# A change to a kernel

A Trainium2 kernel in Tile. Each change is traced through the code before it is run; then its result is given, and at the end why.

## The inputs

From the reference program:

~~~python
D_MODEL = 1024
BATCH = 1
SEQ = 2048
DEPTH = 1
CHUNK = 64
HEAD_DIM = 64
CONV_GROUPS = 8
CONV_DIM = CONV_GROUPS * HEAD_DIM
RWKV_HEADS = 8
RWKV_DIM = RWKV_HEADS * HEAD_DIM
MIX_DIM = CONV_DIM + RWKV_DIM
CONV_K = 3
DECAY_RANK = 64
ICLR_RANK = 64
GATE_RANK = 160
D_FF = 2816
RWKV_COLS = 3 * RWKV_DIM + DECAY_RANK + ICLR_RANK + GATE_RANK
IN_COLS = 3 * CONV_DIM + RWKV_COLS
RMS_EPS = 1e-6
GN_EPS = HEAD_DIM * 1e-5
kernel_name = 'hybrid_shortconv_rwkv7_convffn_block'
_drawn_inputs = setup_inputs
def setup_inputs(seed: int = 0) -> dict:
    key = jax.random.key(seed)
    ks = iter(jax.random.split(key, 32))
    nrm = lambda shape, s: jax.random.normal(next(ks), shape, jnp.float32) * s
    L = DEPTH
    return {
        'x': jax.random.normal(next(ks), (BATCH, SEQ, D_MODEL), jnp.float32),
        'pre_mix_g': 1.0 + nrm((L, D_MODEL), 0.02),
        'w_in': nrm((L, D_MODEL, IN_COLS), D_MODEL ** -0.5),
        'conv_a_w': nrm((L, CONV_K, CONV_DIM), 0.5),
        'shift_mu': jax.random.uniform(next(ks), (L, RWKV_COLS), jnp.float32),
        'w0': jax.random.uniform(next(ks), (L, RWKV_DIM), jnp.float32, -6.0, 0.0),
        'w2': nrm((L, DECAY_RANK, RWKV_DIM), 0.1),
        'a0': nrm((L, RWKV_DIM), 0.1),
        'a2': nrm((L, ICLR_RANK, RWKV_DIM), ICLR_RANK ** -0.5),
        'g2': nrm((L, GATE_RANK, RWKV_DIM), GATE_RANK ** -0.5),
        'k_k': 0.85 + nrm((L, RWKV_DIM), 0.02),
        'k_a': 1.0 + nrm((L, RWKV_DIM), 0.02),
        'r_k': nrm((L, RWKV_HEADS, HEAD_DIM), 0.1),
        'lnx_w': 1.0 + nrm((L, RWKV_DIM), 0.02),
        'lnx_b': nrm((L, RWKV_DIM), 0.01),
        'w_out': nrm((L, MIX_DIM, D_MODEL), MIX_DIM ** -0.5),
        'post_mix_g': 1.0 + nrm((L, D_MODEL), 0.02),
        'pre_ffn_g': 1.0 + nrm((L, D_MODEL), 0.02),
        'w_up': nrm((L, D_MODEL, 2 * D_FF), D_MODEL ** -0.5),
        'ffn_conv_w': nrm((L, CONV_K, 2 * D_FF), 0.5),
        'ffn_conv_b': nrm((L, 2 * D_FF), 0.01),
        'w_down': nrm((L, D_FF, D_MODEL), D_FF ** -0.5),
        'post_ffn_g': 1.0 + nrm((L, D_MODEL), 0.02),
    }
def setup_inputs(seed=0):
    import zlib
    import numpy as np
    out = dict(_drawn_inputs(seed))
    spreads = {}
    factors = {'w2': 3.252,
     'a0': 3.448,
     'k_k': 15.791,
     'k_a': 5.65,
     'lnx_w': 6.178,
     'lnx_b': 29.639,
     'post_mix_g': 3.467,
     'pre_ffn_g': 3.44,
     'ffn_conv_b': 5.976,
     'post_ffn_g': 17.191}
    for name, (base, spread) in spreads.items():
        noise = np.random.default_rng([zlib.crc32(name.encode()), seed]).standard_normal(out[name].shape)
        drawn = base * np.exp(spread * noise) if base else spread * noise
        out[name] = __import__('jax').numpy.asarray(drawn.astype(out[name].dtype))
    for name, factor in factors.items():
        out[name] = (out[name] * factor).astype(out[name].dtype)
    return out
~~~

## The kernel

This version passes the check below. Parts that the changes do not touch are left out, as marked.

~~~python
import math
from contextlib import ExitStack
import concourse.bass as bass
import concourse.tile as tile
from concourse import mybir
from concourse._compat import with_exitstack
F32 = mybir.dt.float32
F32R = mybir.dt.float32r
I32 = mybir.dt.int32
AF = mybir.ActivationFunctionType
ALU = mybir.AluOpType
PSUM = bass.MemoryType.PSUM
DRAM = bass.MemoryType.DRAM
D = 1024
SEQ = 2048
TB = 512
NB = SEQ // TB
KT = D // 128
DFF = 2816
NF = DFF // 128
NCH = TB // 64
# ... lines 22 to 27 left out
for _n, _c in (("pre_mix_g", 8), ("mu", 15), ("conv_a", 12), ("a0", 4), ("k_k", 4), ("k_a", 4),
               ("r_k", 4), ("lnx_w", 4), ("lnx_b", 4), ("post_mix_g", 8), ("pre_ffn_g", 8),
# ... lines 30 to 41 left out
class View:
    def __init__(self, tile_, path=(), box=None, frozen=False):
        self.tile, self.path, self.box, self.frozen = tile_, path, box, frozen
    def __getitem__(self, idx):
        box = self.box
        if not self.frozen:
            ix = idx if isinstance(idx, tuple) else (idx,)
            new, d = list(box), 0
            drop = []
            for i in ix:
# ... lines 52 to 54 left out
                if isinstance(i, slice):
                    a, z, _ = i.indices(hi - lo)
# ... lines 57 to 84 left out
class PlannedTile(View):
    def __init__(self, plan, pool, shape, dtype, tag, name, bufs):
        super().__init__(self, (), tuple((0, n) for n in shape))
        self.plan, self.pool, self.shape, self.dtype = plan, pool, shape, dtype
        self.tag, self.name, self.bufs = tag, name, bufs
        self.real, self.touched, self.live, self.closed = None, [], [], False
        plan.tiles.append(self)
    def get(self):
        if self.real is None:
            self.real = self.pool.tile(list(self.shape), self.dtype, tag=self.tag, name=self.name,
                                       bufs=self.bufs)
        return self.real
class PlannedPool:
    def __init__(self, plan, pool, psum, bufs):
        self.plan, self.pool, self.psum, self.bufs, self.rings = plan, pool, psum, bufs, {}
    def tile(self, shape, dtype, tag=None, name=None, bufs=None):
        bufs = bufs or self.bufs
        t = PlannedTile(self.plan, self.pool, shape, dtype, tag or name, name, bufs)
        t.psum = self.psum
        ring = self.rings.setdefault(t.tag, [])
        t.before = ring[-bufs] if len(ring) >= bufs else None
        ring.append(t)
        return t
class Plan:
    ENGINES = ("tensor", "vector", "scalar", "gpsimd", "sync")
    def __init__(self, tc):
        self.tc, self.nc, self.ops, self.tiles, self.rank = tc, tc.nc, [], [], 0
        for e in self.ENGINES:
            setattr(self, e, _Recorder(self, e))
    def pool(self, ctx, name, bufs=1, space=None):
        kw = {"space": space} if space is not None else {}
        real = ctx.enter_context(self.tc.tile_pool(name=name, bufs=bufs, **kw))
        return PlannedPool(self, real, space == PSUM, bufs)
    def record(self, engine, method, args, kw):
        i = len(self.ops)
# ... lines 120 to 122 left out
        for role, v in views:
# ... lines 124 to 128 left out
            assert not t.closed, f"{t.name} is used after its place went on"
            keep, alone = [], True
            for j, w, b in t.live:
                hit = all(lo < hi2 and lo2 < hi for (lo, hi), (lo2, hi2) in zip(box, b))
                if hit and (w or write):
                    preds.add(j)
                    alone = False
                inside = all(lo <= lo2 and hi2 <= hi for (lo, hi), (lo2, hi2) in zip(box, b))
                if not (write and inside):
                    keep.append((j, w, b))
            if alone and t.before is not None:
                preds.update(t.before.touched)
            keep.append((i, write, box))
            t.live = keep
            t.touched.append(i)
        preds.discard(i)
        self.ops.append((engine, method, args, kw, preds, self.rank, self.cost(engine, method, args, kw)))
# ... lines 146 to 152 left out
    def cost(self, engine, method, args, kw):
# ... lines 154 to 166 left out
        src = kw.get("in0", kw.get("in_", args[1] if len(args) > 1 else None))
        psum = isinstance(src, View) and src.tile.psum
# ... lines 169 to 185 left out
    def run(self):
        ops = self.ops
        n = len(ops)
        succ = [[] for _ in range(n)]
        left = [0] * n
        for i, o in enumerate(ops):
# ... lines 192 to 199 left out
        for i in range(n):
            if not left[i]:
                heapq.heappush(waiting[ops[i][0]], (0.0, ops[i][5], i))
        order = []
        while len(order) < n:
# ... lines 205 to 215 left out
            while waiting[e] and waiting[e][0][0] <= s:
                _, r, i = heapq.heappop(waiting[e])
                heapq.heappush(able[e], (r, i))
            _, i = heapq.heappop(able[e])
            busy = ops[i][6]
            free[e] = s + busy
            order.append(i)
            move = 0
            if e == "sync":
                kw = ops[i][3]
                move = 512 * self._n(kw["out"] if isinstance(kw["out"], View) else kw["in_"])
            for k in succ[i]:
                ready[k] = max(ready[k], s + busy + self.delay(e, ops[k][0], move))
                left[k] -= 1
                if not left[k]:
                    heapq.heappush(waiting[ops[k][0]], (ready[k], ops[k][5], k))
# ... lines 232 to 246 stand in the diff
    def __getattr__(self, method):
        return lambda *a, **k: self.plan.record(self.engine, method, a, k)
DEBUG = False
R_CHAIN, R_EVAC, R_PREP, R_OPERAND, R_WEIGHT, R_GEMM = range(6)
@with_exitstack
def tile_block(ctx: ExitStack, tc: tile.TileContext, x_tok, x_t, w_in, w_out, w_up, w_down,
               vecs, w2g, a2z, g2a, cst, out_t):
    nc = plan = Plan(tc)
    act = nc.scalar.activation
    dve = nc.vector
    pool_e = nc.gpsimd
# ... lines 258 to 264 stand in the diff
    nc.sync.dma_start(out=ccom, in_=cst[:, 0:NC_COMMON])
    ident = ccom[:, 0:128]
    ones = ccom[:, 128:256]
# ... lines 268 to 274 stand in the diff
        return hi, lo
    def split(src, hi, lo, lo_engine):
        act(hi, src, AF.Copy)
        lo_engine.tensor_tensor(out=lo, in0=src, in1=hi.bitcast(F32), op=ALU.subtract)
    def gemm(ps, src, nk, xs, name):
        old = plan.rank
        for k0 in range(0, nk, 4):
            n = min(4, nk - k0)
            plan.rank = R_WEIGHT
            raw = wst.tile([128, 4, 128], F32, tag="wraw", name=f"{name}_r{k0}", bufs=WB[0])
            nc.sync.dma_start(out=raw[:, 0:n, :], in_=src[:, k0:k0 + n, :])
            hi = wst.tile([128, 4, 128], F32R, tag="whi", name=f"{name}_h{k0}", bufs=WB[1])
            lo = wst.tile([128, 4, 128], F32R, tag="wlo", name=f"{name}_l{k0}", bufs=WB[1])
            split(raw[:, 0:n, :], hi[:, 0:n, :], lo[:, 0:n, :], pool_e)
            plan.rank = R_GEMM
            for k in range(n):
                wh, wl = hi[:, k, :], lo[:, k, :]
                ah, al = xs[k0 + k]
                nc.tensor.matmul(ps, wh, ah, start=(k0 + k == 0), stop=False)
                nc.tensor.matmul(ps, wh, al, start=False, stop=False)
                nc.tensor.matmul(ps, wl, ah, start=False, stop=(k0 + k == nk - 1))
        plan.rank = old
    def rsqrt(pool, xv, shape, name, negate=False, bufs=2, out=None, stg=""):
        y = out
        if y is None:
            y = pool.tile(shape, F32, tag=f"nr_y{stg}", name=f"{name}_y", bufs=bufs)
        t = pool.tile(shape, F32, tag=f"nr_t{stg}", name=f"{name}_t", bufs=bufs)
        dve.tensor_scalar(out=y.bitcast(I32), in0=xv.bitcast(I32), scalar1=-0.5,
                          scalar2=1597463007.0, op0=ALU.mult, op1=ALU.add)
        for it in range(3):
            neg = negate and it == 2
            dve.tensor_tensor(out=t, in0=y, in1=y, op=ALU.mult)
            dve.scalar_tensor_tensor(out=t, in0=t, scalar=0.5 if neg else -0.5, in1=xv,
                                     op0=ALU.mult, op1=ALU.mult)
# ... lines 309 to 331 stand in the diff
        return ps[:, 0:4]
# ... lines 333 to 339 stand in the diff
        psM = plan.pool(mctx, "psM", 1, PSUM)
        psS = plan.pool(mctx, "psS", 1, PSUM)
        psC = plan.pool(mctx, "psC", 1, PSUM)
        cm = m2.tile([128, NC_CONST - NC_COMMON], F32, name="cm")
        nc.sync.dma_start(out=cm, in_=cst[:, NC_COMMON:])
        def c_(name, n):
# ... lines 346 to 349 left out
        w2g_s = m2.tile([128, 512], F32, name="w2g_s")
        nc.sync.dma_start(out=w2g_s, in_=w2g)
        a2_s = m2.tile([128, 512], F32, name="a2_s")
        nc.sync.dma_start(out=a2_s, in_=a2z)
        g2_s = m2.tile([128, 512], F32, name="g2_s")
        nc.sync.dma_start(out=g2_s, in_=g2a)
        omm = m2.tile([128, 15], F32, name="omm")
        dve.tensor_scalar(out=omm, in0=vec[:, _V["mu"]:_V["mu"] + 15], scalar1=-1.0, scalar2=1.0,
                          op0=ALU.mult, op1=ALU.add)
        ha0 = m2.tile([128, 4], F32, name="ha0")
        dve.tensor_scalar(out=ha0, in0=vec[:, _V["a0"]:_V["a0"] + 4], scalar1=0.5, scalar2=None,
                          op0=ALU.mult)
        hka = m2.tile([128, 4], F32, name="hka")
        dve.tensor_scalar(out=hka, in0=vec[:, _V["k_a"]:_V["k_a"] + 4], scalar1=0.5, scalar2=None,
                          op0=ALU.mult)
        oka = m2.tile([128, 4], F32, name="oka")
        dve.tensor_scalar(out=oka, in0=vec[:, _V["k_a"]:_V["k_a"] + 4], scalar1=-0.5, scalar2=1.0,
                          op0=ALU.mult, op1=ALU.add)
        carry = m2.tile([128, 15], F32, name="carry")
        pool_e.memset(carry, 0.0)
        ucar = m2.tile([128, 4, 2], F32, name="ucar")
        pool_e.memset(ucar, 0.0)
        state = [m2.tile([128, 64], F32, name=f"state{p}") for p in range(4)]
# ... lines 373 to 380 stand in the diff
            def tmp(name, stg="m"):
                return m2.tile([128, TB], F32, tag=f"tmp{stg}", name=name,
                               bufs=4 if stg == "m" else 1)
            def shifted(ps, j, out, rows=slice(0, 128)):
                tq = m1.tile([128, TB + 1], F32, tag="tq", name="tq", bufs=2)
                pool_e.tensor_copy(out=tq[rows, 0:1], in_=carry[rows, j:j + 1])
                act(tq[rows, 1:TB + 1], ps[rows, :], AF.Copy, scale=v_("mu", j, rows))
                pool_e.tensor_copy(out=carry[rows, j:j + 1], in_=tq[rows, TB:TB + 1])
# ... lines 389 to 402 stand in the diff
                ss = m2.tile([128, 128], F32, tag=f"ssn{stg}", name=f"{name}s")
                if c1 is None:
                    dve.tensor_scalar(out=ss, in0=sps, scalar1=c0, scalar2=None, op0=op0)
                else:
# ... lines 407 to 413 stand in the diff
                return bc
# ... lines 415 to 421 stand in the diff
                for t, n in ((3, "k"), (7, "v"), (11, "r")):
                    w = TB + 64 if n == "v" else TB
                    q = m1.tile([128, w], F32, tag=f"q{n}", name=f"{n}{pn}", bufs=2)
                    shifted(proj(t + p, f"{n}p{pn}"), t + p, q[:, 0:TB])
                    qs.append(q)
                kq, vq, rq = qs
                pool_e.tensor_copy(out=vq[:, TB:TB + 64], in_=vq[:, 0:64])
                pc_ = slice(p * 128, (p + 1) * 128)
                plan.rank = R_PREP
                zps = psM.tile([128, 4, 128], F32, tag="m", name=f"z{pn}")
                for s in range(4):
                    nc.tensor.matmul(zps[:, s, :], twd[0:65, s * 128:(s + 1) * 128],
                                     w2g_s[0:65, pc_], start=True, stop=True)
                th1 = m2.tile([128, 4, 128], F32, tag="th1", name=f"th1{pn}")
                act(th1, zps, AF.Tanh, scale=0.5)
                dve.tensor_scalar(out=th1, in0=th1, scalar1=1.0, scalar2=None, op0=ALU.add)
                lps = psM.tile([128, NCH, 64], F32, tag="m", name=f"L{pn}")
# ... lines 439 to 441 left out
                ee = m2.tile([128, NCH, 65], F32, tag="ee", name=f"ee{pn}", bufs=1)
                pool_e.memset(ee[:, :, 0:1], 1.0)
                act(ee[:, :, 1:65], lps, AF.Exp, scale=C_DECAY)
                ei = m2.tile([128, NCH, 64], F32, tag="ei", name=f"ei{pn}", bufs=1)
                act(ei, lps, AF.Exp, scale=-C_DECAY)
                pct = m2.tile([128, NCH], F32, tag="pct", name=f"pct{pn}", bufs=2)
                pool_e.tensor_copy(out=pct, in_=ee[:, :, 64])
                aps = psM.tile([128, TB], F32, tag="m", name=f"a{pn}")
                nc.tensor.matmul(aps, a2_s[64:128, pc_], q0[64:128, :], start=True, stop=True)
                tha = tmp(f"tha{pn}")
                act(tha, aps, AF.Tanh, scale=0.5, bias=ha0[:, p:p + 1])
                kps = head_inv(kq, v_("k_k", p), ALU.max, 1e-24, None, f"kn{pn}", "m", negate=True)
                nkk = tmp(f"nkk{pn}")
                dve.scalar_tensor_tensor(out=nkk, in0=kq, scalar=v_("k_k", p), in1=kps,
                                         op0=ALU.mult, op1=ALU.mult)
                k4 = tmp(f"k4{pn}")
                pool_e.tensor_scalar(out=k4, in0=tha, scalar1=hka[:, p:p + 1],
                                     scalar2=oka[:, p:p + 1], op0=ALU.mult, op1=ALU.add)
                pool_e.tensor_tensor(out=k4, in0=k4, in1=kq, op=ALU.mult)
                dve.scalar_tensor_tensor(out=tha, in0=tha, scalar=1.0,
                                         in1=ei.rearrange("p c t -> p (c t)"),
                                         op0=ALU.add, op1=ALU.mult)
                armk = m2.tile([128, 2, NCH, 128], F32, tag="armk", name=f"armk{pn}", bufs=2)
                nbt = m2.tile([128, NCH, 128], F32, tag="nbt", name=f"nbt{pn}", bufs=2)
                bkt = m2.tile([128, 2, NCH, 64], F32, tag="bkt", name=f"bkt{pn}", bufs=2)
                sav = m2.tile([128, 2, NCH, 64], F32, tag="sav", name=f"sav{pn}", bufs=2)
                sv = m2.tile([128, 2, NCH, 64], F32, tag="sv", name=f"sv{pn}", bufs=2)
                bn = m2.tile([128, TB], F32, tag="bn", name=f"bn{pn}", bufs=2)
                bk = m2.tile([128, NCH, 128], F32, tag="bkn", name=f"bk{pn}", bufs=2)
                k4v, thv, nkv, rv = (z.rearrange("p (c t) -> p c t", t=64)
                                     for z in (k4, tha, nkk, rq))
                for rows, h in halves:
                    bo, ko = (64, 0) if h else (0, 64)
                    dve.tensor_tensor(out=armk[rows, h, :, 0:64], in0=nkv[rows],
                                      in1=ee[rows, :, 0:64], op=ALU.mult)
                    pool_e.tensor_tensor(out=armk[rows, h, :, 64:128], in0=rv[rows],
# ... lines 478 to 481 left out
                    pool_e.tensor_tensor(out=bk[rows, :, ko:ko + 64], in0=k4v[rows],
                                         in1=ei[rows], op=ALU.mult)
                for hf in range(2):
                    vps = psM.tile([128, 4, 128], F32, tag="m", name=f"vt{pn}{hf}")
# ... lines 486 to 489 left out
                    for rows, h in halves:
                        kr = lo_r if h else hi_r
                        act(sav[kr, h, cs, :], vps[kr, :, rows], AF.Copy)
                        act(sv[kr, h, cs, :], vps[kr, :, rows], AF.Copy)
                rkp = tmp(f"rkp{pn}")
                dve.scalar_tensor_tensor(out=rkp, in0=rq, scalar=v_("r_k", p), in1=k4,
                                         op0=ALU.mult, op1=ALU.mult)
                bps = psM.tile([128, TB], F32, tag="m", name=f"bo{pn}")
# ... lines 498 to 513 left out
                for rows, h in halves:
                    tps = psS.tile([128, NCH, 64], F32, tag=f"s{h}", name=f"bt{pn}{h}")
                    for c in range(NCH):
                        nc.tensor.transpose(tps[:, c, :], bk[rows, c, :], ident[rows, rows])
                    act(bkt[:, h, :, :], tps, AF.Copy)
                tt = tts[p % 2]
                nt = m2.tile([128, 32, 32], F32, tag="bkn", name=f"nt{pn}", bufs=2)
                for q in range(4):
                    rows = slice(32 * q, 32 * q + 32)
                    off = 32 * (q % 2)
                    src = nbt[rows].rearrange("p c t -> p t c")[:, off:off + 32, :]
                    dve.transpose(out=nt[rows].rearrange("p t s -> p (t s)"),
                                  in_=src.unsqueeze(2).to_broadcast([32, 32, 4, 8]))
                um = m2.tile([128, 32, 8], F32, tag="um", name=f"um{pn}")
                ut = m2.tile([128, 256], F32, tag="ut", name=f"ut{pn}")
                pool_e.memset(um, 0.0)
                ud = um.rearrange("p i j -> p (i j)")
                for r in range(4):
                    pool_e.tensor_copy(out=ud[:, 8 * r:8 * r + 232:33],
                                       in_=par[:, r:r + 1].to_broadcast([128, 8]))
                for j in range(31, 0, -1):
# ... lines 535 to 541 left out
                    dve.tensor_tensor(out=um[:, 0:j, c0:8], in0=um[:, 0:j, c0:8], in1=pr,
                                      op=ALU.add)
# ... lines 544 to 550 left out
                t1s = m2.tile([128, NCH, 32], F32, tag="t1s", name=f"t1{pn}")
                zs = m2.tile([128, NCH, 32], F32, tag="zs", name=f"zs{pn}")
                ps1 = psM.tile([128, NCH, 32], F32, tag="m", name=f"t1p{pn}")
                for m in range(NCH):
# ... lines 555 to 557 left out
                for r in top:
                    act(t1s[r], ps1[r], AF.Copy)
                ps2 = psM.tile([128, NCH, 32], F32, tag="m", name=f"zp{pn}")
                for m in range(NCH):
                    for r, r2_ in zip(top, bot):
                        nc.tensor.matmul(ps2[r2_, m, :], nbt[r, m, 32:64], t1s[r, m, :],
                                         start=True, stop=True)
                for r2_ in bot:
                    act(zs[r2_], ps2[r2_], AF.Copy)
                ps3 = psM.tile([128, NCH, 32], F32, tag="m", name=f"t21p{pn}")
                for m in range(NCH):
                    for r, r2_ in zip(top, bot):
                        nc.tensor.matmul(ps3[r, m, :], zs[r2_, m, :], tt[r2_, m, 32:64],
                                         start=True, stop=True)
                for r in top:
                    act(tt[r, :, 32:64], ps3[r], AF.Copy)
                plan.rank = R_CHAIN
                yt = m2.tile([128, TB], F32, tag="yt", name=f"yt{pn}")
                for rows, h in halves:
                    pool_e.tensor_copy(out=sv[rows, h, slot(h, 0), :], in_=state[p][rows])
                for c in range(NCH):
                    pc = psC.tile([128, 3, 64], F32, tag="c", name=f"pc{pn}{c}")
                    yp = psC.tile([128, 64], F32, tag="y", name=f"yp{pn}{c}")
                    for rows, h in halves:
                        nc.tensor.matmul(pc[rows, 0, :], armk[:, h, c, 0:64],
                                         sv[:, h, slot(h, c), :], start=True, stop=True)
                    for rows, h in halves:
                        nc.tensor.matmul(yp[rows, :], sv[:, h, slot(h, c), :],
                                         armk[:, h, c, 64:128], start=True, stop=False)
                    rs = m2.tile([128, 64], F32, tag="rs", name=f"rs{pn}{c}", bufs=2)
# ... lines 588 to 593 left out
                    for rows, h in halves:
                        nc.tensor.matmul(pc[rows, 2, :], bkt[:, h, c, :],
# ... lines 596 to 599 left out
                    sn = m2.tile([128, 64], F32, tag="sn", name=f"sn{pn}{c}", bufs=2)
                    dve.tensor_tensor(out=sn, in0=pc[:, 2], in1=state[p], op=ALU.add)
                    dec = pct[:, c:c + 1]
                    if c + 1 < NCH:
                        for rows, h in halves:
                            dve.tensor_scalar(out=sv[rows, h, slot(h, c + 1), :], in0=sn[rows],
                                              scalar1=dec[rows], scalar2=None, op0=ALU.mult)
# ... lines 607 to 613 stand in the diff
                dve.scalar_tensor_tensor(out=yt, in0=yt, scalar=v_("lnx_w", p), in1=bc,
# ... lines 615 to 621 stand in the diff
                nc.sync.dma_start(out=y_d[b][:, 4 + p, :], in_=bn)
            def short_conv(b, j):
                plan.rank = R_EVAC
                nm = f"{b}_{j}"
                u = m1.tile([128, TB + 2], F32, tag="u", name=f"u{nm}", bufs=1)
                pool_e.tensor_copy(out=u[:, 0:2], in_=ucar[:, j, :])
                ps = proj(15 + 3 * j, f"ch{nm}")
                act(u[:, 2:TB + 2], ps, AF.Copy)
                ps = proj(16 + 3 * j, f"cb{nm}")
                dve.tensor_tensor(out=u[:, 2:TB + 2], in0=ps, in1=u[:, 2:TB + 2], op=ALU.mult)
                pool_e.tensor_copy(out=ucar[:, j, :], in_=u[:, TB:TB + 2])
                cv = m1.tile([128, TB], F32, tag="cv", name=f"cv{nm}", bufs=1)
                act(cv, u[:, 2:TB + 2], AF.Copy, scale=v_("conv_a", 8 + j))
                dve.scalar_tensor_tensor(out=cv, in0=u[:, 1:TB + 1], scalar=v_("conv_a", 4 + j),
                                         in1=cv, op0=ALU.mult, op1=ALU.add)
                dve.scalar_tensor_tensor(out=cv, in0=u[:, 0:TB], scalar=v_("conv_a", j),
                                         in1=cv, op0=ALU.mult, op1=ALU.add)
# ... lines 639 to 682 stand in the diff
                    for hf in range(2):
                        xt = m1.tile([128, TB], F32, tag="xt", name=f"xt{b}_{s}{hf}")
                        nc.sync.dma_start(out=xt, in_=x_tok[b * 4 + s][:, hf * TB:(hf + 1) * TB])
                        act(xt, xt, AF.Square, accum_out=s8[:, hf, s:s + 1])
# ... lines 687 to 709 stand in the diff
                                     op0=ALU.mult, op1=ALU.add)
                r3 = slice(96, 128)
                shifted(proj(2, f"gb{b}"), 2, twd, r3)
                act(twd[r3, :], twd[r3, :], AF.Tanh, scale=0.5)
                pool_e.tensor_scalar(out=twd[r3, :], in0=twd[r3, :], scalar1=0.5, scalar2=0.5,
# ... lines 715 to 736 stand in the diff
            act(c, ps, AF.Identity, scale=w[2], bias=v_("fcb", j))
            dve.scalar_tensor_tensor(out=c[:, 1:TB], in0=ps[:, 0:TB - 1], scalar=w[1],
                                     in1=c[:, 1:TB], op0=ALU.mult, op1=ALU.add)
            dve.scalar_tensor_tensor(out=c[:, 2:TB], in0=ps[:, 0:TB - 2], scalar=w[0],
                                     in1=c[:, 2:TB], op0=ALU.mult, op1=ALU.add)
            e = ecar[:, j, :]
            pool_e.tensor_tensor(out=c[:, 0:2], in0=c[:, 0:2], in1=e, op=ALU.add)
            dve.tensor_scalar(out=e, in0=ps[:, TB - 2:TB], scalar1=w[0], scalar2=None,
                              op0=ALU.mult)
# ... lines 746 to 768 stand in the diff
                act(t, cg, AF.Square)
                dve.tensor_scalar(out=t, in0=t, scalar1=0.044715 * GELU_C, scalar2=GELU_C,
                                  op0=ALU.mult, op1=ALU.add)
                dve.tensor_tensor(out=t, in0=t, in1=cg, op=ALU.mult)
                act(t, t, AF.Tanh)
                dve.scalar_tensor_tensor(out=t, in0=t, scalar=1.0, in1=cg, op0=ALU.add,
                                         op1=ALU.mult)
                dve.scalar_tensor_tensor(out=t, in0=t, scalar=0.5, in1=cu, op0=ALU.mult,
                                         op1=ALU.mult)
                hi = f1.tile([128, TB], F32R, tag=f"gh{i}", name=f"gh{b}_{i}")
                lo = f1.tile([128, TB], F32R, tag=f"gl{i}", name=f"gl{b}_{i}")
# ... lines 780 to 803 stand in the diff
                dve.tensor_tensor(out=hk, in0=fd, in1=hk, op=ALU.add)
                nc.sync.dma_start(out=out_t[:, b, d, :], in_=hk)
        plan.run()
def _cols(np, v):
    return np.ascontiguousarray(v.reshape(-1, 128).T)
def _tiles(np, w):
# ... lines 810 to 834 left out
def prepare(np, i):
    x = i["x"][0]
    w = i["w_in"][0]
# ... lines 838 to 847 left out
    cols = [_cols(np, i["pre_mix_g"][0]), _cols(np, mu_t), _cols(np, i["conv_a_w"][0].reshape(-1))]
# ... lines 849 to 851 left out
    for n in ("lnx_w", "lnx_b", "post_mix_g", "pre_ffn_g", "post_ffn_g"):
# ... lines 853 to 857 left out
    return {
        "x_tok": np.ascontiguousarray(x.reshape(16, 128, D)),
        "x_t": np.ascontiguousarray(x.reshape(NB, TB, KT, 128).transpose(3, 0, 2, 1)),
        "w_in": _tiles(np, np.concatenate(parts, 1)),
        "w_out": _tiles(np, i["w_out"][0]),
        "w_up": _tiles(np, i["w_up"][0]),
# ... lines 864 to 871 left out
def kernel(**inputs):
# ... lines 873 to 879 left out
    for name, a in prepare(_np, {k: _np.asarray(v) for k, v in inputs.items()}).items():
        arrays[f"in_{name}"] = a
        args.append(nc.dram_tensor(f"in_{name}", a.shape, _mybir.dt.from_np(a.dtype),
                                   kind="ExternalInput").ap())
    args.append(nc.dram_tensor("out_t", (128, NB, KT, TB), F32, kind="ExternalOutput").ap())
# ... lines 885 to 889 left out
~~~

## The check

Each version is built for the chip and then run in the instruction-level simulator with its race detector on. The run must end, and the outputs must be finite and agree with the reference within bounds. A version can fail by a data race, a semaphore race, a deadlock, NaN or inf, wrong values, a read of memory that it has not written, or a refusal by the build. The simulator fills memory that was never written with NaN and refuses most reads of bytes that still belong to an earlier tile. Tile gives a tile its slot at its first write; tiles of one tag take their slots in the order in which the code first writes them, while other ready work may be reordered; a deadlock over slots is found when the kernel is built. The race detector takes semaphore waits and drains, with what follows from them, as order. Queue order serves between TensorE's matmuls and transposes, except in the row-tile case below; on another engine it does not order a compute instruction's write after an earlier compute instruction's read, whatever the distance. It also counts as data races, when nothing orders them, two engines on one PSUM bank and 32-partition quadrant, reads included; two matmuls from different row tiles of one tiling mode into one bank and quadrant; and two Pool instructions in which different Q7 cores both read or both write the same 16 partitions, the cores being counted from each operand's start partition. A wait on an engine's compute instruction covers its earlier compute instructions. Most reads of SBUF or PSUM bytes last written under another tensor's name are refused, padding included.

## Change 1, to the kernel above

~~~diff
--- before.py
+++ after.py
@@ -232,15 +232,18 @@
         self.order_ = order
         self.makespan = max(free.values())
         if DEBUG: print("MAKESPAN", self.makespan, {e: sum(o[6] for o in ops if o[0]==e) for e in self.ENGINES})
+        self.emit(order)
+        self.ops = []
+        for t in self.tiles:
+            t.live, t.touched = [], []
+    def emit(self, order):
+        ops = self.ops
         real = lambda v: v.resolve() if isinstance(v, View) else v
         with self.tc.manual_schedule():
             for i in order:
                 e, m, args, kw = ops[i][:4]
                 getattr(getattr(self.nc, e), m)(*[real(a) for a in args],
                                                 **{k: real(a) for k, a in kw.items()})
-        self.ops = []
-        for t in self.tiles:
-            t.live, t.touched = [], []
 class _Recorder:
     def __init__(self, plan, engine):
         self.plan, self.engine = plan, engine
@@ -258,7 +261,9 @@
     dram = plan.pool(ctx, "dram", 1, DRAM)
     com = plan.pool(ctx, "com", 1)
     wst = plan.pool(ctx, "wst", 1)
+    o1 = plan.pool(ctx, "o1", 1)
     psA = plan.pool(ctx, "psA", 2, PSUM)
+    psN = plan.pool(ctx, "psN", 1, PSUM)
     vec = com.tile([128, NV], F32, name="vec")
     nc.sync.dma_start(out=vec, in_=vecs)
     ccom = com.tile([128, NC_COMMON], F32, name="ccom")
@@ -268,7 +273,6 @@
     def v_(name, j, rows=slice(0, 128)):
         c = _V[name] + j
         return vec[rows, c:c + 1]
-    xh = xl = None
     def new_operand(name):
         hi = [com.tile([128, TB], F32R, tag=f"xh{k}", name=f"{name}_h{k}") for k in range(KT)]
         lo = [com.tile([128, TB], F32R, tag=f"xl{k}", name=f"{name}_l{k}") for k in range(KT)]
@@ -309,23 +313,23 @@
             dve.scalar_tensor_tensor(out=y, in0=t, scalar=-1.5 if neg else 1.5, in1=y,
                                      op0=ALU.add, op1=ALU.mult)
         return y
-    def inv_rms(pool, ss, name, out):
-        ms = pool.tile([128, 4], F32, tag="rs_ms", name=f"{name}_ms", bufs=2)
+    def inv_rms(ss, name, out):
+        ms = o1.tile([128, 4], F32, tag="rs_ms", name=f"{name}_ms", bufs=2)
         dve.tensor_scalar(out=ms, in0=ss, scalar1=1.0 / D, scalar2=RMS_EPS,
                           op0=ALU.mult, op1=ALU.add)
-        rsqrt(pool, ms, [128, 4], name, out=out)
-    def over_partitions(pool, pspool, y, name, tag):
-        dg = pool.tile([128, 4, 128], F32, tag="dg", name=f"{name}_dg", bufs=1)
+        rsqrt(o1, ms, [128, 4], name, out=out)
+    def over_partitions(y, name, pool, tag):
+        dg = o1.tile([128, 4, 128], F32, tag="dg", name=f"{name}_dg", bufs=1)
         for s in range(4):
             dve.tensor_scalar(out=dg[:, s, :], in0=ident, scalar1=y[:, s:s + 1], scalar2=None,
                               op0=ALU.mult)
-        ps = pspool.tile([128, TB], F32, tag="g", name=f"{name}_ps")
+        ps = psN.tile([128, TB], F32, tag="g", name=f"{name}_ps")
         nc.tensor.matmul(ps, ones, dg.rearrange("p s t -> p (s t)"), start=True, stop=True)
         rb = pool.tile([128, TB], F32, tag=tag, name=f"{name}_rb", bufs=1)
         act(rb, ps, AF.Copy)
         return rb
-    def token_sums(pool, pspool, acc, name):
-        ps = pspool.tile([128, TB], F32, tag="g", name=f"{name}_tsum")
+    def token_sums(acc, name):
+        ps = psN.tile([128, TB], F32, tag="g", name=f"{name}_tsum")
         for s in range(4):
             nc.tensor.matmul(ps[:, s:s + 1], acc[:, s * 128:(s + 1) * 128], ones[:, 0:1],
                              start=True, stop=True)
@@ -333,7 +337,57 @@
     y_d = [dram.tile([128, KT, TB], F32, name=f"y_d{b}") for b in range(NB)]
     h_d = [dram.tile([128, KT, TB], F32, name=f"h_d{b}") for b in range(NB)]
     mix_d = [dram.tile([128, KT, TB], F32, name=f"mix_d{b}") for b in range(NB)]
+    ro = [com.tile([128, 4], F32, name=f"ro_{b}") for b in range(NB)]
     r2 = [com.tile([128, 4], F32, name=f"r2_{b}") for b in range(NB)]
+    def add_squares(acc, src, i, name):
+        if i == 0:
+            act(acc, src, AF.Square)
+        else:
+            sq = o1.tile([128, TB], F32, tag="sq", name=f"{name}_sq{i}")
+            act(sq, src, AF.Square)
+            pool_e.tensor_tensor(out=acc, in0=acc, in1=sq, op=ALU.add)
+    def new_acc(name):
+        return o1.tile([128, TB], F32, tag="acc", name=name)
+    def ld(src, name, tag="st", bufs=2):
+        t = o1.tile([128, TB], F32, tag=tag, name=name, bufs=bufs)
+        nc.sync.dma_start(out=t, in_=src)
+        return t
+    def out_proj(b):
+        plan.rank = R_OPERAND
+        xh, xl = new_operand(f"y{b}")
+        for k in range(KT):
+            split(ld(y_d[b][:, k, :], f"yk{b}_{k}"), xh[k], xl[k], dve)
+        acc = new_acc(f"oacc{b}")
+        for d in range(KT):
+            ps = psA.tile([128, TB], F32, tag="a", name=f"op{b}_{d}")
+            gemm(ps, w_out[d], KT, list(zip(xh, xl)), f"wo{b}_{d}")
+            ov = o1.tile([128, TB], F32, tag="ov", name=f"ov{b}_{d}", bufs=2)
+            act(ov, ps, AF.Copy)
+            nc.sync.dma_start(out=mix_d[b][:, d, :], in_=ov)
+            add_squares(acc, ov, d, f"o{b}")
+        inv_rms(token_sums(acc, f"on{b}"), f"on{b}", ro[b])
+    def residual(b):
+        plan.rank = R_OPERAND
+        rb = over_partitions(ro[b], f"on{b}", o1, "nrb")
+        acc = new_acc(f"hacc{b}")
+        for d in range(KT):
+            md = ld(mix_d[b][:, d, :], f"md{b}_{d}", "ov")
+            xo = ld(x_t[:, b, d, :], f"xo{b}_{d}", "xo", 1)
+            dve.scalar_tensor_tensor(out=md, in0=md, scalar=v_("post_mix_g", d), in1=rb,
+                                     op0=ALU.mult, op1=ALU.mult)
+            dve.tensor_tensor(out=md, in0=md, in1=xo, op=ALU.add)
+            nc.sync.dma_start(out=h_d[b][:, d, :], in_=md)
+            add_squares(acc, md, d, f"h{b}")
+        inv_rms(token_sums(acc, f"hn{b}"), f"hn{b}", r2[b])
+    def normed_operand(src, g, rb, name):
+        plan.rank = R_OPERAND
+        xh, xl = new_operand(name)
+        for k in range(KT):
+            xk = ld(src(k), f"{name}_{k}")
+            dve.scalar_tensor_tensor(out=xk, in0=xk, scalar=v_(g, k), in1=rb,
+                                     op0=ALU.mult, op1=ALU.mult)
+            split(xk, xh[k], xl[k], dve)
+        return list(zip(xh, xl))
     WB = (3, 4)
     with ExitStack() as mctx:
         m2 = plan.pool(mctx, "m2", 1)
@@ -373,8 +427,9 @@
         tts = [m2.tile([128, NCH, 64], F32, name=f"tt{i}") for i in range(2)]
         for t in state + tts:
             pool_e.memset(t, 0.0)
-        twd = m2.tile([128, TB], F32, name="twd")
-        pool_e.memset(twd[64:65, :], 1.0)
+        twds = [m2.tile([128, TB], F32, name=f"twd{i}") for i in range(2)]
+        for t in twds:
+            pool_e.memset(t[64:65, :], 1.0)
         with ExitStack() as ictx:
             m1 = plan.pool(ictx, "m1", 1)
             lo_r, hi_r = slice(0, 64), slice(64, 128)
@@ -389,14 +444,16 @@
                 dve.scalar_tensor_tensor(out=out[rows, :], in0=ps[rows, :],
                                          scalar=omm[rows, j:j + 1], in1=tq[rows, 0:TB],
                                          op0=ALU.mult, op1=ALU.add)
+            xs = None
             def proj(j, name):
                 ps = psA.tile([128, TB], F32, tag="a", name=f"{name}_ps")
-                gemm(ps, w_in[j], KT, list(zip(xh, xl)), name)
+                gemm(ps, w_in[j], KT, xs, name)
                 return ps
             def head_inv(src, scale, op0, c0, c1, name, stg, **kw):
                 sq = tmp(f"{name}sq", stg)
                 act(sq, src, AF.Square, scale=scale)
-                sps = psM.tile([128, 128], F32, tag=stg, name=f"{name}ps")
+                pool = psM if stg == "m" else psN
+                sps = pool.tile([128, 128], F32, tag=stg, name=f"{name}ps")
                 for q in range(4):
                     nc.tensor.matmul(sps[32 * q:32 * q + 32, :], selm,
                                      sq[:, q * 128:(q + 1) * 128], start=True, stop=True)
@@ -407,7 +464,7 @@
                     dve.tensor_scalar(out=ss, in0=sps, scalar1=c0, scalar2=c1, op0=op0,
                                       op1=ALU.add)
                 y = rsqrt(m2, ss, [128, 128], name, stg=stg, bufs=1, **kw)
-                bc = psM.tile([128, TB], F32, tag=stg, name=f"{name}bc")
+                bc = pool.tile([128, TB], F32, tag=stg, name=f"{name}bc")
                 for q in range(4):
                     nc.tensor.matmul(bc[:, q * 128:(q + 1) * 128],
                                      selb[:, q * 128:(q + 1) * 128], y, start=True, stop=True)
@@ -415,7 +472,7 @@
             def slot(h, c):
                 return c if h else (c - 1) % NCH
             halves = ((lo_r, 0), (hi_r, 1))
-            def mix_pair(b, p, q0, sgd):
+            def mix_pair(b, p, q0, sgd, twd):
                 pn = f"{b}_{p}"
                 plan.rank = R_EVAC
                 qs = []
@@ -607,7 +664,7 @@
                     pool_e.tensor_scalar(out=state[p], in0=sn, scalar1=dec, scalar2=None,
                                          op0=ALU.mult)
                     act(yt[:, c * 64:(c + 1) * 64], yp, AF.Copy)
-                yc = psM.tile([128, TB], F32, tag="g", name=f"yc{pn}")
+                yc = psN.tile([128, TB], F32, tag="g", name=f"yc{pn}")
                 nc.tensor.matmul(yc, cent, yt, start=True, stop=True)
                 act(yt, yc, AF.Copy)
                 bc = head_inv(yt, 1.0, ALU.mult, 1.0 / 64, GN_EPS, f"gn{pn}", "g")
@@ -615,7 +672,7 @@
                                          op0=ALU.mult, op1=ALU.mult)
                 dve.scalar_tensor_tensor(out=bn, in0=yt, scalar=v_("lnx_b", p), in1=bn,
                                          op0=ALU.add, op1=ALU.add)
-                gp = psM.tile([128, TB], F32, tag="g", name=f"gg{pn}")
+                gp = psN.tile([128, TB], F32, tag="g", name=f"gg{pn}")
                 nc.tensor.matmul(gp, g2_s[:, pc_], sgd, start=True, stop=False)
                 nc.tensor.matmul(gp, w2g_s[96:128, pc_], twd[96:128, :], start=False, stop=True)
                 dve.tensor_tensor(out=bn, in0=bn, in1=gp, op=ALU.mult)
@@ -639,44 +696,6 @@
                 ps = proj(17 + 3 * j, f"cc{nm}")
                 dve.tensor_tensor(out=cv, in0=ps, in1=cv, op=ALU.mult)
                 nc.sync.dma_start(out=y_d[b][:, j, :], in_=cv)
-            def add_squares(acc, src, i, nm):
-                if i == 0:
-                    act(acc, src, AF.Square)
-                else:
-                    sq = m1.tile([128, TB], F32, tag="osq", name=f"{nm}_sq{i}", bufs=1)
-                    act(sq, src, AF.Square)
-                    pool_e.tensor_tensor(out=acc, in0=acc, in1=sq, op=ALU.add)
-            def out_proj(b):
-                nonlocal xh, xl
-                plan.rank = R_OPERAND
-                xh, xl = new_operand(f"y{b}")
-                for k in range(KT):
-                    yk = m1.tile([128, TB], F32, tag="st", name=f"yk{b}_{k}", bufs=2)
-                    nc.sync.dma_start(out=yk, in_=y_d[b][:, k, :])
-                    split(yk, xh[k], xl[k], dve)
-                acc = m1.tile([128, TB], F32, tag="oacc", name=f"oacc{b}")
-                for d in range(KT):
-                    ps = psA.tile([128, TB], F32, tag="a", name=f"op{b}_{d}")
-                    gemm(ps, w_out[d], KT, list(zip(xh, xl)), f"wo{b}_{d}")
-                    ov = m1.tile([128, TB], F32, tag="ov", name=f"ov{b}_{d}", bufs=2)
-                    act(ov, ps, AF.Copy)
-                    nc.sync.dma_start(out=mix_d[b][:, d, :], in_=ov)
-                    add_squares(acc, ov, d, f"o{b}")
-                ro = m1.tile([128, 4], F32, tag="ro", name=f"ro{b}")
-                inv_rms(m1, token_sums(m1, psM, acc, f"on{b}"), f"on{b}", ro)
-                rb = over_partitions(m1, psM, ro, f"on{b}", "orb")
-                acc = m1.tile([128, TB], F32, tag="oacc", name=f"hacc{b}")
-                for d in range(KT):
-                    md = m1.tile([128, TB], F32, tag="ov", name=f"md{b}_{d}", bufs=2)
-                    nc.sync.dma_start(out=md, in_=mix_d[b][:, d, :])
-                    xo = m1.tile([128, TB], F32, tag="xo", name=f"xo{b}_{d}", bufs=1)
-                    nc.sync.dma_start(out=xo, in_=x_t[:, b, d, :])
-                    dve.scalar_tensor_tensor(out=md, in0=md, scalar=v_("post_mix_g", d), in1=rb,
-                                             op0=ALU.mult, op1=ALU.mult)
-                    dve.tensor_tensor(out=md, in0=md, in1=xo, op=ALU.add)
-                    nc.sync.dma_start(out=h_d[b][:, d, :], in_=md)
-                    add_squares(acc, md, d, f"h{b}")
-                inv_rms(m1, token_sums(m1, psM, acc, f"hn{b}"), f"hn{b}", r2[b])
             def input_scale(b):
                 s8 = m1.tile([128, 2, 4], F32, tag="ss", name=f"ss{b}")
                 for s in range(4):
@@ -687,23 +706,17 @@
                 ss = s8[:, 0, :]
                 dve.tensor_tensor(out=ss, in0=ss, in1=s8[:, 1, :], op=ALU.add)
                 rx = m1.tile([128, 4], F32, tag="rx", name=f"rx{b}")
-                inv_rms(m1, ss, f"pn{b}", rx)
-                return over_partitions(m1, psM, rx, f"pn{b}", "rb")
+                inv_rms(ss, f"pn{b}", rx)
+                return over_partitions(rx, f"pn{b}", m1, "rb")
             rb = input_scale(0)
             for b in range(NB):
-                plan.rank = R_OPERAND
-                xh, xl = new_operand(f"x{b}")
-                for k in range(KT):
-                    xk = m1.tile([128, TB], F32, tag="st", name=f"xk{b}_{k}", bufs=2)
-                    nc.sync.dma_start(out=xk, in_=x_t[:, b, k, :])
-                    dve.scalar_tensor_tensor(out=xk, in0=xk, scalar=v_("pre_mix_g", k), in1=rb,
-                                             op0=ALU.mult, op1=ALU.mult)
-                    split(xk, xh[k], xl[k], dve)
+                xs = normed_operand(lambda k: x_t[:, b, k, :], "pre_mix_g", rb, f"x{b}")
                 plan.rank = R_EVAC
-                q0 = m2.tile([128, TB], F32, tag="q0", name=f"q0_{b}")
+                twd = twds[b % 2]
+                q0 = m2.tile([128, TB], F32, tag="q0", name=f"q0_{b}", bufs=2)
                 shifted(proj(0, f"wa{b}"), 0, q0)
                 act(twd[0:64, :], q0[0:64, :], AF.Tanh)
-                sgd = m2.tile([128, TB], F32, tag="sgd", name=f"sgd{b}")
+                sgd = m2.tile([128, TB], F32, tag="sgd", name=f"sgd{b}", bufs=2)
                 shifted(proj(1, f"ga{b}"), 1, sgd)
                 act(sgd, sgd, AF.Tanh, scale=0.5)
                 pool_e.tensor_scalar(out=sgd, in0=sgd, scalar1=0.5, scalar2=0.5,
@@ -715,22 +728,24 @@
                                      op0=ALU.mult, op1=ALU.add)
                 if b + 1 < NB:
                     rb = input_scale(b + 1)
+                last = b == NB - 1
                 for p in range(4):
-                    mix_pair(b, p, q0, sgd)
+                    mix_pair(b, p, q0, sgd, twd)
+                    if not last:
+                        short_conv(b, p)
+                for p in range(4 if last else 0):
                     short_conv(b, p)
                 if b > 0:
                     out_proj(b - 1)
+                    residual(b - 1)
             out_proj(NB - 1)
             plan.run()
     WB = (3, 4)
     with ExitStack() as fctx:
         f1 = plan.pool(fctx, "f1", 1)
         psD = plan.pool(fctx, "psD", 2, PSUM)
-        psN = plan.pool(fctx, "psN", 2, PSUM)
         ecar = f1.tile([128, 2 * NF, 2], F32, name="ecar")
         pool_e.memset(ecar, 0.0)
-        def ld(name, tag):
-            return f1.tile([128, TB], F32, tag=tag, name=name, bufs=2)
         def conv(ps, j, name):
             c = f1.tile([128, TB], F32, tag="cv", name=name, bufs=4)
             w = [v_("fcw", i * 2 * NF + j) for i in range(3)]
@@ -746,23 +761,21 @@
             dve.scalar_tensor_tensor(out=e[:, 0:1], in0=ps[:, TB - 1:TB], scalar=w[1],
                                      in1=e[:, 0:1], op0=ALU.mult, op1=ALU.add)
             return c
+        def operand(b):
+            plan.rank = R_OPERAND
+            rb = over_partitions(r2[b], f"hb{b}", o1, "nrb")
+            return normed_operand(lambda k: h_d[b][:, k, :], "pre_ffn_g", rb, f"hn{b}")
+        xs = operand(0)
         for b in range(NB):
-            plan.rank = R_OPERAND
-            rb = over_partitions(f1, psN, r2[b], f"hb{b}", "rb")
-            xh, xl = new_operand(f"hnx{b}")
-            for k in range(KT):
-                hk = ld(f"hk{b}_{k}", "st")
-                nc.sync.dma_start(out=hk, in_=h_d[b][:, k, :])
-                dve.scalar_tensor_tensor(out=hk, in0=hk, scalar=v_("pre_ffn_g", k), in1=rb,
-                                         op0=ALU.mult, op1=ALU.mult)
-                split(hk, xh[k], xl[k], dve)
+            if b == 0:
+                residual(NB - 1)
             gh, gl = [], []
             plan.rank = R_EVAC
             for i in range(NF):
                 cs = []
                 for j in (i, NF + i):
                     ps = psA.tile([128, TB], F32, tag="a", name=f"up{b}_{j}")
-                    gemm(ps, w_up[j], KT, list(zip(xh, xl)), f"wu{b}_{j}")
+                    gemm(ps, w_up[j], KT, xs, f"wu{b}_{j}")
                     cs.append(conv(ps, j, f"cv{b}_{j}"))
                 cg, cu = cs
                 t = f1.tile([128, TB], F32, tag="gt", name=f"gt{b}_{i}", bufs=2)
@@ -780,24 +793,21 @@
                 split(t, hi, lo, dve)
                 gh.append(hi)
                 gl.append(lo)
+            if b + 1 < NB:
+                xs = operand(b + 1)
+            plan.rank = R_EVAC
             fo = f1.tile([128, KT, TB], F32, tag="fo", name=f"fo{b}")
-            acc = f1.tile([128, TB], F32, tag="acc", name=f"facc{b}")
+            acc = new_acc(f"facc{b}")
             for d in range(KT):
                 ps = psD.tile([128, TB], F32, tag="d", name=f"dn{b}_{d}")
                 gemm(ps, w_down[d], NF, list(zip(gh, gl)), f"wd{b}_{d}")
                 act(fo[:, d, :], ps, AF.Copy)
-                if d == 0:
-                    act(acc, fo[:, d, :], AF.Square)
-                else:
-                    sq = f1.tile([128, TB], F32, tag="sq", name=f"fsq{b}_{d}", bufs=1)
-                    act(sq, fo[:, d, :], AF.Square)
-                    pool_e.tensor_tensor(out=acc, in0=acc, in1=sq, op=ALU.add)
+                add_squares(acc, fo[:, d, :], d, f"f{b}")
             rf = f1.tile([128, 4], F32, tag="rf", name=f"rf{b}")
-            inv_rms(f1, token_sums(f1, psN, acc, f"fn{b}"), f"fn{b}", rf)
-            rb = over_partitions(f1, psN, rf, f"fn{b}", "frb")
+            inv_rms(token_sums(acc, f"fn{b}"), f"fn{b}", rf)
+            rb = over_partitions(rf, f"fn{b}", o1, "nrb")
             for d in range(KT):
-                hk = ld(f"ho{b}_{d}", "ho")
-                nc.sync.dma_start(out=hk, in_=h_d[b][:, d, :])
+                hk = ld(h_d[b][:, d, :], f"ho{b}_{d}", "ov")
                 fd = fo[:, d, :]
                 dve.scalar_tensor_tensor(out=fd, in0=fd, scalar=v_("post_ffn_g", d), in1=rb,
                                          op0=ALU.mult, op1=ALU.mult)
~~~

### Trace

1. The diff, hunk by hunk.
- `Plan.run`: the emission loop moves into `emit(order)`; `ops`, `live` and `touched` are cleared after it.
- New pools `o1` (SBUF) and `psN` (PSUM, bufs 1) at kernel scope; `xh = xl = None` goes.
- `inv_rms`, `over_partitions` and `token_sums` take `o1` and `psN`, tag "g".
- `ro` becomes four tiles in `com`. `add_squares`, `new_acc`, `ld`, `out_proj`, `residual` and `normed_operand` stand at kernel scope, with tags "sq", "acc", "st", "ov", "xo", "nrb".
- `twd` becomes `twds[0..1]`; `proj` uses `xs`; `head_inv` takes `psN` for stage "g"; `yc` and `gp` move to `psN`.
- `q0` and `sgd` get `bufs=2`; in the last block the short convolutions follow all the pairs; `residual(b - 1)` follows `out_proj(b - 1)`.
- FFN phase: its own `psN` and `ld` go; `operand(b + 1)` is built before the down projection; `residual(NB - 1)` runs in this phase.

2. `emit`. `self.emit(order)` runs before `self.ops = []`, and `emit` reads `self.ops` first. The operations and their order are those of the old loop. Closed by `ops = self.ops`.

3. PSUM banks. In the mix phase: `psA` tag "a" with bufs 2 is 2 banks; `psN` "g" 1; `psM` now "m" only, 1; `psS` "s0", "s1" 2; `psC` "c", "y" 2. That is 8, the size of PSUM. Before it was 2 + 2 ("m", "g") + 2 + 2 = 8. In the FFN phase: `psA` 2, `psD` 2, `psN` 1, so 5. PSUM fits.

4. The single "g" bank. Is a tile read after its successor is first written? In `mix_pair`, `yc` is copied by `act(yt, yc, AF.Copy)`; then `sps` is read into `ss`; then `bc` is read by the `lnx_w` instruction; then `gp` is written. `token_sums` returns a slice that `inv_rms` reads before the following `over_partitions` tile. Each last read is recorded before the next first write, and `preds.update(t.before.touched)` orders them. No fault here.

5. Names and operand lifetime. `proj` closes over `xs`, which the block loop assigns in the same function scope. For b=0, `xs` comes from `normed_operand` on x; all `proj` calls precede `out_proj`. For b=1, `out_proj(0)` rewrites the `xh`/`xl` tags only after the last `short_conv`, and b=2 makes a new `xs`. In the FFN, `xs = operand(b + 1)` follows the last up `gemm` of block b. `lambda k: h_d[b][:, k, :]` binds the `b` of `operand`. No use of a closed tile appears.

6. Data of the norms. `ro[b]` is written by the `rsqrt` with `out=out` in `out_proj(b)` and read by `residual(b)`. For b=3 the write is in the first run and the read in the second; `com` lives through both. `r2[3]` is written by `residual(3)`, recorded before `operand(3)`, which comes at the end of the up loop of b=2. `h_d[3]` likewise. `operand(0)` reads `h_d[0]`, written by `residual(0)` in block 1. Shared "nrb" has bufs 1: `operand(0)` consumes its tile before `residual(3)` takes the place, and `operand(b + 1)` consumes its own before the "fn" tile does.

7. `twds`. Both get `pool_e.memset(t[64:65, :], 1.0)`. Rows 0:64 and 96:128 are written per block; the matmuls read 0:65 and 96:128. Rows 65:96 are not read in the printed lines. Block 2 rewrites `twds[0]` after the recorded reads of block 0. The operands are the same kind as before.

8. SBUF space, mix phase, bytes per partition. What does the growth come to? The `o1` tags replace `m1` tags of the same size: "dg", "sq", "acc", "nrb", "xo" at 2048 each, "st" and "ov" at 4096 each, 18432 in all. The real growth is one more `twd`, one more `q0` and one more `sgd`, 3 x 2048 = 6144. That needs a full sum.
- `com`: `vec` about 1056, `ccom` at least 1024, `xh` and `xl` 16 x 2048 = 32768, `r2` and `ro` 256: 35104.
- `wst`: 3 x 2048 + 8 x 2048 = 22528.
- `o1`: 18432 + 128 = 18560.
- `m2`, fixed: three weights 6144, small vectors 256, `state` 1024, `tts` 4096, `twds` 4096: 15616.
- `m2`, tags: tmp 8192 + 2048; "ssn" 1024; "nr" 2048; `th1` 2048; `ee` 2080; `ei` 2048; `pct` 64; `armk` 16384; `nbt`, `bkt`, `sav`, `sv` and "bkn" at 8192 each, 40960; `bn` 4096; `um`, `ut`, `t1s`, `zs` 4096; `yt` 2048; `rs` and `sn` 1024; `q0` 4096; `sgd` 4096: 96352.
- `m1`: "tq" 4160, "qk" 4096, "qv" 4608, "qr" 4096, "u" 2080, "cv" 2048, "xt" 2048, "ss" and "rx" 64, "rb" 2048: 25248.

The sum is 35104 + 22528 + 18560 + 15616 + 96352 + 25248 = 213408, without `cm`.

9. `cm` and the limit. The lines that name the constants are left out, but the uses bound `cm` if they are cut from it: `selb[:, q * 128:(q + 1) * 128]` to q=3 needs 512 columns, `cent` 128, `selm` 32 and `par` 4, so 676 columns, 2704 bytes. The total is then at least 216112. The Trainium skill (SBUF page) gives 224 KiB active per partition with 16 KiB for DMA descriptors, so about 208 KiB, 212992 bytes. The excess is about 3100 bytes, more if the omitted lines hold another tile.

10. Does the sum contradict the version that passes? Before, the same count is 216112 - 6144, less about 100 for `ro`, or about 209870. That fits under 212992 with about 3100 to spare. A growth of 6144 is roughly twice that slack. Tags in one pool do not lend each other slots, and `com`, `wst`, `o1`, `m2` and `m1` are all open until the first `plan.run()` ends. The sum stands.

11. FFN phase: 35104 + 22528 + 18560 plus `f1` (gate operands 90112, `fo` 16384, "cv" 8192, "gt" 4096, `ecar` 352, `rf` 32), so 195360. It fits.

12. Weighing. The reordered recording, the shared PSUM bank and the carried norms close. The extra `q0`, `sgd` and `twd` buffers take the mix phase past the usable SBUF on every schedule, and allocation precedes any run. What is uncertain is the `cm` width and the exact limit. The forecast is that the build finds no space for the mix pools.

Verdict before the run: the build refuses it (chance of passing: 17 in 100).

### Result

The version was refused by the build.

~~~text
ValueError: Not enough space for pool "m1" with 24.65625 kb per partition, max_allocated=0 in MemoryType.SB. There was 19.9375 kb per partition left
  Pool allocated at kernel.py:116
  line 896, in kernel: tile_block(tc, *args)
~~~

## Trying a fix

Steps 8 to 12 found it: the message's 24.65625 kb is step 8's 25248 bytes for `m1`, while 19.9375 kb, 20416 bytes, is left. The shortage is 4832. Sharing slots of scratch tiles with disjoint uses supplies it and keeps the change's double buffers.

~~~diff
--- before.py
+++ after.py
@@ -320,5 +320,5 @@
         rsqrt(o1, ms, [128, 4], name, out=out)
     def over_partitions(y, name, pool, tag):
-        dg = o1.tile([128, 4, 128], F32, tag="dg", name=f"{name}_dg", bufs=1)
+        dg = o1.tile([128, 4, 128], F32, tag="sq", name=f"{name}_dg", bufs=1)
         for s in range(4):
             dve.tensor_scalar(out=dg[:, s, :], in0=ident, scalar1=y[:, s:s + 1], scalar2=None,
@@ -607,5 +607,5 @@
                 bot = (slice(32, 64), slice(96, 128))
                 t1s = m2.tile([128, NCH, 32], F32, tag="t1s", name=f"t1{pn}")
-                zs = m2.tile([128, NCH, 32], F32, tag="zs", name=f"zs{pn}")
+                zs = m2.tile([128, NCH, 32], F32, tag="t1s", name=f"zs{pn}")
                 ps1 = psM.tile([128, NCH, 32], F32, tag="m", name=f"t1p{pn}")
                 for m in range(NCH):
@@ -701,6 +701,5 @@
                 for s in range(4):
                     for hf in range(2):
-                        xt = m1.tile([128, TB], F32, tag="xt", name=f"xt{b}_{s}{hf}")
-                        nc.sync.dma_start(out=xt, in_=x_tok[b * 4 + s][:, hf * TB:(hf + 1) * TB])
+                        xt = ld(x_tok[b * 4 + s][:, hf * TB:(hf + 1) * TB], f"xt{b}_{s}{hf}", "xo", 1)
                         act(xt, xt, AF.Square, accum_out=s8[:, hf, s:s + 1])
                 ss = s8[:, 0, :]
~~~

`xt` in the slot of "xo" frees 2048 bytes, `dg` in that of "sq" 2048, `zs` in that of "t1s" 1024: 5120 against 4832, a margin of 288. Each shared tag has one buffer, and every tile's last use is recorded before its successor's first write, so no closed tile is used. The new waits follow recorded order. The risk is a fault behind the refusal, in the build's slot order or in the reordered phases. Chance of passing: 80 in 100.

The patched version passed the check.

The pass confirms that 5120 bytes freed cover the shortage, though no hunk was tested alone, and the patched version was not run on a chip. This cures the fault: the second `q0`, `sgd` and `twd` stay. Given up is some freedom of overlap: `xt` waits on "xo", `dg` on "sq", and the next pair's `t1s` on `zs`. By the tries' count 288 bytes remain, so another 2048-byte slot would be refused.

## Why change 1 failed

The sizes of pools open together must fit the space that the build can give out in one partition, whatever the order of the instructions; the rule comes from the message. The move from `m1` into `o1` was nearly neutral, while the second `q0`, `sgd` and `twd` added 6144 bytes and `ro` about 96. What protected these lines before was only a spare of about 1408 bytes, with one slot for each of the three.

On a chip. The build refuses this version, so no program exists and nothing reaches a chip.

The trace in hindsight. Steps 8 and 9 decided it; the growth of 6144 is right apart from `ro`.

Step 9 is false in "The excess is about 3100 bytes": the shortage is 4832, though the step allowed for more in omitted tiles. Step 10 is false in "about 3100 to spare" and "roughly twice that slack": about 1408 were spare, and 6144 is over four times that.

The width of `cm` in step 9 and of `vec` in step 8 rested on left-out lines. The result settles that the pools do not fit, but neither the exact limit nor those widths. The ordering in steps 4 to 7 and the FFN space in step 11 could not be tested by a refused build; the patched version keeps that structure, with a slightly smaller `o1`, and passes.

To carry over. When a change doubles buffers while moving others between pools, cancel the moved tiles, then add the new slots in bytes over every pool open at the same time. Even one extra 2048-byte slot can exceed the slack of a nearly full partition, as it would have exceeded the 1408 bytes here.
